# A change to a kernel

A Trainium2 kernel in raw Bass. Each change is traced through the code before it is run; then its result is given, and at the end why.

## The inputs

From the reference program:

~~~python
D_MODEL = 1024
BATCH = 1
SEQ = 256
DEPTH = 2
GRID_W = 64
CTX_LEN = 256
BLOCK = 128
EPS = 1e-6
ROPE_THETA = 10000.0
A_HEADS = 8
A_KV_HEADS = 2
A_HEAD_DIM = 128
A_Q = A_HEADS * A_HEAD_DIM
A_KV = A_KV_HEADS * A_HEAD_DIM
B_WIDTH = 512
B_CONV = 31
EVEN_IN = A_Q + 2 * A_KV + 2 * B_WIDTH
EVEN_OUT = A_Q + B_WIDTH
C_HEADS = 16
C_KV_HEADS = 2
C_HEAD_DIM = 64
C_WINDOW = 128
C_Q = C_HEADS * C_HEAD_DIM
C_KV = C_KV_HEADS * C_HEAD_DIM
D_INNER = 1024
D_HEAD_DIM = 64
D_HEADS = D_INNER // D_HEAD_DIM
D_STATE = 128
D_GROUPS = 2
D_CONV = 5
D_CHUNK = 128
D_XBC = D_INNER + 2 * D_GROUPS * D_STATE
ODD_CTX_LO = C_Q
ODD_CTX_HI = C_Q + 2 * C_KV + D_XBC + 2 * D_HEADS
ODD_IN = ODD_CTX_HI + D_INNER
ODD_OUT = C_Q + D_INNER
FFN_HIDDEN = -(-8 * D_MODEL // (3 * 256)) * 256
kernel_name = 'hybrid_prefix_diffusion_trunk'
~~~

The reference program's inputs, by name, type and shape:

~~~text
x: float32 [1, 256, 1024]
c: float32 [1, 1024]
ctx: float32 [1, 256, 1024]
c_ctx: float32 [1024]
mod_w: float32 [2, 1024, 6144]
mod_b: float32 [2, 6144]
norm1_g: float32 [2, 1024]
norm2_g: float32 [2, 1024]
ffn_w_in: float32 [2, 1024, 5632]
ffn_w_out: float32 [2, 2816, 1024]
ev_w_in: float32 [1, 1024, 2560]
ev_w_out: float32 [1, 1536, 1024]
ev_q_g: float32 [1, 128]
ev_k_g: float32 [1, 128]
ev_dw_w: float32 [1, 31, 512]
ev_dw_b: float32 [1, 512]
ev_cn_g: float32 [1, 512]
ev_cn_b: float32 [1, 512]
od_w_in: float32 [1, 1024, 3872]
od_w_out: float32 [1, 2048, 1024]
od_q_g: float32 [1, 64]
od_k_g: float32 [1, 64]
od_sink: float32 [1, 16]
od_conv_w: float32 [1, 5, 1536]
od_conv_b: float32 [1, 1536]
od_dt_bias: float32 [1, 2, 16]
od_A_log: float32 [1, 2, 16]
od_D: float32 [1, 16]
od_gnorm_g: float32 [1, 1024]
~~~

## The kernel

This version passes the check below. Parts that the changes do not touch are left out, as marked.

~~~python
import math
from contextlib import ExitStack
import numpy as np
import concourse.bass as bass
from concourse import mybir
F32 = mybir.dt.float32
F32R = mybir.dt.float32r
BF16 = mybir.dt.bfloat16
ALU = mybir.AluOpType
ACT = mybir.ActivationFunctionType
AX = mybir.AxisListType
P = 128
D = 1024
KD = D // P
LAT = 256
CTX = 256
T = LAT + CTX
TT = T // P
LT = LAT // P
# ... lines 20 to 27 left out
S_HEADS, S_HD, S_STATE, S_GROUPS, S_CONV = 16, 64, 128, 2, 5
S_INNER = S_HEADS * S_HD
XBC_T = (S_INNER + 2 * S_GROUPS * S_STATE) // P
FFN = 2816
HALF = (12, 10)
BC = 256
RAW_SLOTS = 4
# ... lines 35 to 92 left out
DWB, CNG, CNB, CVB, GNG, CVEC, AQG, AKG, CQG, CKG, CVW = 128, 132, 136, 140, 152, 160, 176, 177, 178, 179, 180
# ... lines 94 to 109 left out
def build_trunk(nc, a, out):
    with ExitStack() as ctx:
# ... lines 112 to 119 left out
        def region(size):
            start = place[0]
            place[0] += (size + 31) // 32 * 32
            assert place[0] <= base + room, (place[0], base + room)
            return start
        def view(name, shape, offset, dtype=F32):
            return nc.alloc_sbuf_tensor_at(name, [P] + list(shape), dtype, offset=offset)
        r_x, r_h, r_big = region(KD * T * 4), region(2 * KD * T * 4), region(2 * 12 * T * 4)
        r_raw, r_split = region(RAW_SLOTS * 8192), region(4 * 8192)
        r_const, r_misc = region(CONST_N * 4), region(29632)
        X = view("X", [KD, T], r_x)
# ... lines 131 to 142 left out
        vec = view("vec", [VEC_N], region(VEC_N * 4))
        cvec = view("cvec", [KD, 32], region(1024))
        mod = view("mod", [DEPTH, 48, 2], region(768))
        gain = view("gain", [4, KD, 2], region(256))
        rows = view("rows", [96], region(384))
        qsc = view("qsc", [TT, 16], region(256))
        r_sm = region(192)
# ... lines 150 to 157 stand in the diff
        vrow = view("vrow", [3, P], r_big)
        n_h = view("n_h", [4, T], r_misc)
        n_h0 = view("n_h0", [KD, T], r_misc)
# ... lines 161 to 191 left out
        stack = view("stack", [32], r_misc + 28672)
        dts = view("dts", [8, TT * 32], r_misc + 24576)
        dt_, da = dts[:, 6, :], dts[:, 7, :]
        XB = view("XB", [XBC_T, 2, LAT + S_CONV - 1], r_big)
        r_xc = r_big + 24960
        XC = view("XC", [10, T], r_xc)
# ... lines 198 to 222 stand in the diff
        f_gate = view("f_gate", [2, T], r_misc)
        f_h = view("f_h", [2, T], r_misc + 4096)
        otile = view("otile", [LT, D], r_h)
        def cst(name, lo=0, hi=None, p0=0, p1=P):
            s, n = CONST_COLS[name]
            return const[p0:p1, s + lo:s + (n if hi is None else hi)]
        acc = psum("acc", [P, 4, 512])
        pmod = psum("pmod", [P, 512])
        p5 = psum("p5", [P, 512])
        p67 = psum("p67", [P, 2, 512])
# ... lines 233 to 239 stand in the diff
                S[name] = sem(name)
            return S[name]
        raw_loaded = [s(f"raw_loaded{i}") for i in range(RAW_SLOTS)]
        hi_split, lo_split, block_done = s("hi_split"), s("lo_split"), s("block_done")
# ... lines 244 to 275 left out
        NW = lambda: sum(i[0] == "w" for i in stream)
        def add_ffn(l):
            FF.append((len(stream), NW()))
            for half, nt in enumerate(HALF):
                t0 = sum(HALF[:half])
# ... lines 281 to 298 left out
        C_OUT = NW()
# ... lines 300 to 302 left out
        stream += od_out_blocks[1:]
        add_ffn(1)
# ... lines 305 to 311 stand in the diff
        w_index = {r: n for n, r in enumerate(w_raw)}
        m_index = {r: n for n, r in enumerate(m_raw)}
        def raw_block(r, kt, cols=BC):
            return raw[:, r % RAW_SLOTS, 0:kt * cols].rearrange("p (k n) -> p k n", k=kt)
        def split_block(w, kt, cols=BC):
# ... lines 317 to 336 left out
        def _(sp):
            for t in range(0, TT, LT):
                src = (a["x"] if t < LT else a["ctx"])[0]
                sp.dma_start(xin[:, t:t + LT, :], src.rearrange("(t p) d -> p t d", p=P)).then_inc(s("x_loaded"), 16)
# ... lines 341 to 377 left out
            def load_ffn(l):
                r, w = FF[l]
                for half, nt in enumerate(HALF):
                    t0 = sum(HALF[:half])
# ... lines 382 to 430 left out
            sp.wait_ge(s("out_stored"), 16 * 2 * LT)
        def splitters(eng, kind):
            def split(w, it=None, parts=(0, 1)):
# ... lines 434 to 436 left out
                if kind == "hi":
                    eng.wait_ge(raw_loaded[r % RAW_SLOTS], at(16 * (r // RAW_SLOTS + 1), it, 16))
                    if w >= 2:
                        eng.wait_ge(block_done, at(w - 1, it, 4))
# ... lines 441 to 447 left out
                else:
                    for part in parts:
                        c0, c1 = ((0, 4 * cols), (4 * cols, n))[part]
                        eng.wait_ge(hi_split, at(2 * w + part + 1, it, 8))
                        nc.vector.tensor_tensor(w_lo[:, w % 2, c0:c1], raw[:, r % RAW_SLOTS, c0:c1],
                                                w_hi[:, w % 2, c0:c1].bitcast(F32), ALU.subtract).then_inc(lo_split, 1)
            return split
        def conv_C(i):
            if i < 10:
                return (XC[:, i, :].rearrange("p (s t) -> p s t", s=2), lambda tap: XB[:, i, :, tap:tap + LAT])
            return Cc[:, i - 10, :], lambda tap: XB[:, i, 0, tap:tap + LAT]
        LOW_DVE = (0, 1, 3, 5, 7)
# ... lines 460 to 466 stand in the diff
            return j + (j > 1)
        def cvw(tap, i):
# ... lines 469 to 496 left out
        def _(pool):
            step = Chain(pool, s("pool_step"))
            nc.gpsimd.memset(U[:, :, :, :], 0.0).then_inc(s("pads_A"), 1)
            for f in range(KD):
# ... lines 501 to 505 left out
                nc.gpsimd.tensor_tensor(Hlo[:, f, :], n_h0[:, f, :], Hhi[:, f, :].bitcast(F32), ALU.subtract)\
                    .then_inc(s("h_lo"), 1)
            pool.wait_ge(s("h_lo"), 3 * KD)
# ... lines 509 to 525 stand in the diff
            split = splitters(act, "hi")
            A = nc.scalar.activation
# ... lines 528 to 530 left out
            def square(n, f, t, updates=0):
# ... lines 532 to 537 left out
                A(n_sq[:, f % 2, 0:t], X[:, f, 0:t], ACT.Square).then_inc(s("sq_ready"), 1)
            for f in range(1, KD, 2):
                act.wait_ge(s("xT_done"), f + 1)
                A(X[:, f, :], acc[:, f % 4, :], ACT.Copy).then_inc(s("xT_act"), 1)
# ... lines 542 to 584 left out
            for n, (kind, _, _) in enumerate(blocksA):
# ... lines 586 to 603 left out
                if kind in ("k", "q"):
# ... lines 605 to 610 left out
                    A(QK[:, 2 * nk:2 * nk + 2, :], acc[:, lo:lo + 2, :], ACT.Copy,
                      scale=vec[:, g0:g0 + 1]).then_inc(read_act, 1)
# ... lines 613 to 617 left out
            A(qsc[:, :, :], p5[:, 0:P].rearrange("p (t h) -> p t h", t=TT)[:, :, 0:16], ACT.Sqrt, scale=1.0 / A_HD,
              bias=epsc[:, 0:1]).then_inc(s("qsc_root"), 1)
            def attention(layer, units, O_hi, tile_units, pr, prT, nk_of, qcol, at_end, sink=None, between=None):
# ... lines 621 to 625 left out
                def exp(u):
# ... lines 627 to 631 left out
                    A(pr[:, u % 3, c0 * P:T], sbank[u % 3][:, c0 * P:T], ACT.Exp, scale=qcol(u),
                      bias=sm[:, u % 3, 1:2], accum_out=sm[:, u % 3, 2:3]).then_inc(s("exp_done"), 1)
# ... lines 634 to 662 left out
            def conv_activation():
                split(A_OUT + 1)
                for n, i in enumerate(CONV_ORDER):
# ... lines 666 to 669 left out
                    step(A(yz[:, i % 2, :], yc[:, i, :], ACT.Silu, scale=vec[:, CNG + i:CNG + i + 1],
                           bias=vec[:, CNB + i:CNB + i + 1]))
# ... lines 672 to 722 left out
            nq = 0
# ... lines 724 to 731 left out
            for n, (kind, _, _) in enumerate(blocksC):
# ... lines 733 to 735 left out
                if n == 5:
# ... lines 737 to 740 left out
                    A(dts[:, 2, 0:32], ALOG, ACT.Exp).then_inc(s("spexp_ready"), 1)
# ... lines 742 to 751 left out
                act.wait_ge(block_done, w + n + 1)
                if kind == "x":
# ... lines 754 to 764 left out
                    else:
                        A(XB[:, 10:12, 0, 2:2 + LAT], acc[:, lo:lo + 2, 0:LAT], ACT.Copy).then_inc(read_act, 1)
                elif kind == "dt":
                    A(dtT[:, :], acc[:, lo, :], ACT.Copy).then_inc(read_act, 1)
                elif kind == "kv":
                    step(A(sqK, acc[:, lo, :].rearrange("p (s t) -> p s t", s=2), ACT.Square))
                    step(A(Kc[:, :], acc[:, lo, :], ACT.Copy, scale=vec[:, CKG:CKG + 1]))
                    A(vT[:, :], acc[:, lo + 1, :], ACT.Copy).then_inc(read_act, 1)
                elif kind == "q":
                    if nq >= 2:
                        act.wait_ge(s("aux_done"), 5 + nq)
                    step(A(sqQ[nq % 2], acc[:, lo:lo + 2, 0:LAT], ACT.Square))
                    A(Q[:, 2 * nq:2 * nq + 2, :], acc[:, lo:lo + 2, 0:LAT], ACT.Copy, scale=vec[:, CQG:CQG + 1])\
                        .then_inc(read_act, 1)
                    if nq == 0:
                        act.wait_ge(s("aux_done"), 6)
                        A(kroot, p5[:, :].rearrange("p (s t) -> p s t", s=2), ACT.Sqrt, scale=1.0 / C_HD, bias=epsc[:, 0:1])\
# ... lines 782 to 838 stand in the diff
                        act.wait_ge(s("yn_C"), f + 1)
                        A(mixC_hi[:, 8 + f, :], yN[:, f, :], ACT.Copy).then_inc(s("mixC_hi_done"), 1)
            def exp_pair(p):
# ... lines 842 to 845 left out
                for e in range(2):
                    h = 2 * tile + e
                    A(probC[:, p % 3, e, :], acc[:, 2 * (p % 2) + e, :], ACT.Exp, scale=qsc[:, t, h:h + 1],
                      bias=smC[:, p % 3, 1, e:e + 1], accum_out=smC[:, p % 3, 2, e:e + 1]).then_inc(s("expC_done"), 1)
                act.wait_ge(s("skC_ready"), p + 1)
                A(smC[:, p % 3, 3, :], smC[:, p % 3, 7, :], ACT.Exp).then_inc(s("sinkC_done"), 1)
            def out_hi_C(tile):
                act.wait_ge(s("pvC_done"), 2 * tile + 2)
                A(mixC_hi[:, tile, :], p5[:, 0:LAT], ACT.Copy).then_inc(s("o_hi"), 1)
            exp_pair(0)
            for p in range(PAIRS):
# ... lines 857 to 861 left out
                A(probTC[:, p % 2, :, :], p67[:, :, :], ACT.Copy).then_inc(s("pTC_copied"), 1)
# ... lines 863 to 870 left out
            act.wait_ge(s("oT_done1"), 4 * LT)
            A(otile[:, 1, 512:1024], OUT_BANK[1][1][:, :], ACT.Copy).then_inc(s("out_ready1"), 1)
        @block.vector
        def _(dve):
# ... lines 875 to 877 left out
            V_.memset(epsc[:, :], EPS).then_inc(s("cvec_zero"), 1)
# ... lines 879 to 883 left out
                    step(V_.tensor_tensor(both_parts[0:4, :], cst("ident", 0, 2, 0, 4), cst("ident", 2, 4, 0, 4), ALU.add))
# ... lines 885 to 1156 left out
            def conv_centre(u):
# ... lines 1158 to 1160 left out
                for i in {CONV_STATS + 3: (0, 1), CONV_STATS + 4: (2, 3)}.get(u, ()):
                    dve.wait_ge(s("mu_mm"), 1)
                    V_.scalar_tensor_tensor(out=yc[:, i, :], in0=pmod[:, :], scalar=-1.0 / B_WIDTH, in1=Y[:, i, :],
                                            op0=ALU.mult, op1=ALU.add).then_inc(s("yc_ready"), 1)
# ... lines 1165 to 1167 left out
            def conv_norm():
                split(A_OUT + 1)
                dve.wait_ge(s("lrs_spread"), 1)
                for i in CONV_ORDER:
                    V_.tensor_tensor(yc[:, i, :], yc[:, i, :], pmod[:, :], ALU.mult).then_inc(s("yn_ready"), 1)
                for n, i in enumerate(CONV_ORDER):
                    dve.wait_ge(s("mixA_hi"), n + 1)
                    V_.tensor_tensor(hid_lo[:, 8 + i, :], yz[:, i % 2, :], hid_hi[:, 8 + i, :].bitcast(F32),
                                     ALU.subtract).then_inc(s("mixA_lo"), 1)
            attention(0, hid_hi, hid_lo, prob, lambda u: (0, 4) if u % 4 < 2 else (2, 2),
                      lambda u: qsc[:, u % 4, u // 4:u // 4 + 1], conv_norm, between=conv_centre)
            def update(l, g0, pair, m, t, it=None, norm=0):
                for i in range(2):
                    if i and norm:
                        ins.then_inc(s("x_first"), 1)
                        dve.wait_ge(block_done, LAST[norm - 1])
# ... lines 1184 to 1193 left out
            def out_projection(w, l, t, first=0):
                for n, (pair, _) in enumerate(OUT_ORDER[l]):
                    if n >= first:
                        split(w + n + 1)
                    if n in (2, 3, 5):
                        dve.wait_ge(block_done, w + n + 1)
# ... lines 1200 to 1204 left out
            mod_copy(3)
            V_.tensor_copy(identB[:, :], cst("ident")).then_inc(s("maskB_ready"), 1)
# ... lines 1207 to 1212 stand in the diff
                hid = sum(HALF) // 2 * l
                for half, nt in enumerate(HALF):
                    R = FFN_READS[l][2 * half]
                    def up(w, q, it, pair, per, hi, lo):
                        split(w + q + 1, it)
                        dve.wait_ge(block_done, at(w + q + 1, it, 4))
# ... lines 1219 to 1223 left out
                        V_.tensor_tensor(lo, f_h[:, :, 0:t], hi.bitcast(F32), ALU.subtract).then_inc(s("hid_lo_done"), 1)
# ... lines 1225 to 1236 left out
                    if half == 0:
# ... lines 1238 to 1241 left out
                        with dve.Fori(0, 2) as it:
                            for q in range(4):
                                split(w + q + 2, it)
                                if q % 2:
                                    dve.wait_ge(block_done, at(w + q + 1, it, 4))
                                    update(l, G2, q // 2, 2 * (q // 2), t, it)
                    else:
                        for q in range(8):
# ... lines 1250 to 1254 left out
                            elif q % 2:
                                dve.wait_ge(block_done, w + q + 1)
                                update(l, G2, (q // 2) % 2, 2 * (q // 2), t)
                            if l == 1 and q == 6:
                                dve.wait_ge(s("oT_done0"), 4 * LT)
# ... lines 1260 to 1264 left out
            def softplus():
                dve.wait_ge(s("spexp_ready"), 1)
                DTR, e, z2, q, tmp = dts[:, 0, :], dts[:, 1, :], dts[:, 4, :], dts[:, 5, :], dts[:, 3, :]
                step(V_.tensor_scalar(tmp, e, 2.0, None, ALU.add))
# ... lines 1269 to 1272 left out
                for odd in (13, 11, 9, 7, 5, 3):
                    step(V_.scalar_tensor_tensor(out=q, in0=q, scalar=1.0 / odd, in1=z2, op0=ALU.add, op1=ALU.mult))
# ... lines 1275 to 1280 stand in the diff
                                        op1=ALU.mult).then_inc(s("da_ready"), 1)
# ... lines 1282 to 1288 stand in the diff
            def btok_copy(k):
                dve.wait_ge(s("bT_done"), k + 1)
                t = XS_TILES[2 * k]
                V_.tensor_copy(Btok[:, t:t + 2, :], (p6, p5)[k][:, :].rearrange("p (t n) -> p t n", t=2))\
                    .then_inc(s("btok_ready"), 1)
            def xw(n):
                t = SRC[n][0]
# ... lines 1296 to 1298 left out
                else:
                    dve.wait_ge(s("xs_act"), 4)
                    dve.wait_ge(s("xs_dve"), 4)
                    dve.wait_ge(s("xw_used"), n - 1)
                V_.tensor_tensor(XW[:, n % 2, :].rearrange("p (b h n) -> p b h n", b=4, h=4), by_head(XS[t]),
                                 head_cols(DW[:, n, :]), ALU.mult).then_inc(s("xw_ready"), 1)
# ... lines 1305 to 1322 left out
            for n, (kind, _, _) in enumerate(blocksC):
                if n:
                    split(w + n + 1)
                if n == 13:
                    dve.wait_ge(s("aux_done"), 10)
                    V_.tensor_copy(qrowC[:, 0:P], p7[0:16, 0:P])
                    V_.tensor_copy(qrowC[:, P:LAT], p7[32:48, 0:P]).then_inc(s("qrow_ready"), 1)
# ... lines 1330 to 1350 left out
                if n == 4:
                    dve.wait_ge(s("dtT_done"), 1)
                    dve.wait_ge(s("rows_loaded"), 64)
                    V_.tensor_tensor(dts[:, 0, :].rearrange("p (t h) -> p t h", t=TT),
                                     p7[:, 0:TT * 32].rearrange("p (t h) -> p t h", t=TT),
                                     DTB.unsqueeze(1).to_broadcast([P, TT, 32]), ALU.add).then_inc(s("dt_ready"), 1)
                if n == 7:
                    softplus()
                if n == 8:
                    conv_pair(5)
                    dve.wait_ge(s("aux_done"), 6)
# ... lines 1362 to 1368 left out
                        for e in range(2):
                            ins = V_.tensor_copy(K2[64 * e:64 * e + 64, g, :], Kc[64 * g:64 * g + 64, :])
# ... lines 1371 to 1376 stand in the diff
                    rope(Q[:, 2 * nq:2 * nq + 2, :], p6[:, :].rearrange("p (s t) -> p s t", s=2), ropeC, both(cst("cosC")),
# ... lines 1378 to 1413 stand in the diff
            def gate_y(b):
                dve.wait_ge(s("inter_mm"), 2 * b + 2)
                for i in range(2):
                    f = 2 * b + i
                    y = XC[:, f, 0:LAT]
# ... lines 1419 to 1440 stand in the diff
            def gated_norm(p):
                if p == 0:
                    dve.wait_ge(s("yrt_ready"), 1)
                    step(V_.reciprocal(yrs[:, :], yrs[:, :]))
                if p < 4:
                    for f in (2 * p, 2 * p + 1):
                        V_.scalar_tensor_tensor(out=yN[:, f, :], in0=XC[:, f, 0:LAT],
                                                scalar=vec[:, GNG + f:GNG + f + 1], in1=yrs[:, :], op0=ALU.mult,
                                                op1=ALU.mult).then_inc(s("yn_C"), 1)
                if 2 <= p < 6:
                    for f in (2 * p - 4, 2 * p - 3):
                        dve.wait_ge(s("mixC_hi_done"), f + 1)
                        V_.tensor_tensor(mixC_lo[:, 8 + f, :], yN[:, f, :], mixC_hi[:, 8 + f, :].bitcast(F32),
                                         ALU.subtract).then_inc(s("mixC_lo_done"), 1)
            def softmax_pairs(v, u):
# ... lines 1456 to 1471 left out
                if v is not None:
# ... lines 1473 to 1476 left out
                    V_.scalar_tensor_tensor(out=sv[:, 7, :], in0=sv[:, 5, :], scalar=-1.0, in1=SINK[:, heads2],
                                            op0=ALU.mult, op1=ALU.add).then_inc(s("skC_ready"), 1)
# ... lines 1479 to 1507 left out
        def _(pe):
            mm = nc.tensor.matmul
            ident = cst("ident")
            def T_(o, x, n=P):
                return nc.tensor.transpose(o, x, cst("ident", 0, n, 0, n))
# ... lines 1513 to 1591 left out
            def part_ready(w, part, it=None, per=0):
# ... lines 1593 to 1972 left out
            for n, (kind, _, _) in enumerate(blocksC):
# ... lines 1974 to 1983 left out
                elif kind == "dt":
# ... lines 1985 to 1992 left out
                    ins.then_inc(block_done, 1)
                elif n > 1:
# ... lines 1995 to 1997 left out
                    product([acc[:, lo + m, 0:t] for m in range(2)], w_h, w_l, H(t), KD,
                            upper=lambda: part_ready(w + n, 1)).then_inc(block_done, 1)
                if n == 3:
                    pe.wait_ge(read_act, C_READS[2][1])
                    pe.wait_ge(s("stack_ready"), 1)
# ... lines 2003 to 2009 left out
                if n == 8:
                    pe.wait_ge(s("mod_ready"), 5)
                    for t in range(TT):
                        ins = T_(pmod[:, t * P:(t + 1) * P], vT[:, t * P:(t + 1) * P])
                    ins.then_inc(s("vT_done"), 1)
                if n == 9:
# ... lines 2016 to 2027 stand in the diff
                    pe.wait_ge(s("ex_ready"), 1)
                    xs_turn(0)
# ... lines 2030 to 2053 left out
            for n in range(4):
                c, g = n // 2, n % 2
                ins = mm(pmod[:, n * P:(n + 1) * P], XC[:, 8 + g, c * P:(c + 1) * P], Cc[:, g, c * P:(c + 1) * P],
                         start=True, stop=True)
            ins.then_inc(s("cb_mm"), 1)
# ... lines 2059 to 2120 stand in the diff
                    pe.wait_ge(s("expC_done"), 2 * p - 2)
                for e in range(2):
                    rows_ = slice(64 * e, 64 * e + 64)
                    mm(acc[:, 2 * (p % 2) + e, :], Q[rows_, tile, t * P:(t + 1) * P], K2[rows_, tile // 4, :],
                       start=True, stop=False, skip_group_check=True)
# ... lines 2126 to 2138 left out
            def pv_pair(p):
# ... lines 2140 to 2143 left out
                for j in range(TT):
                    for e in range(2):
                        ins = mm(p5[64 * e:64 * e + 64, t * P:(t + 1) * P],
# ... lines 2147 to 2152 stand in the diff
                if p + 2 < PAIRS:
                    scores_pair(p + 2)
                for k in MOD_STEPS_C.get(p, ()):
# ... lines 2156 to 2165 left out
            ffn(1, LAT)
            out_turn(1)
SEG = [(b, c) for b in range(4) for c in range(2)]
# ... lines 2169 to 2179 stand in the diff
OUT_ORDER = ([(0, 0), (1, 0), (0, 1), (1, 1), (2, 0), (2, 1), (3, 0), (3, 1)],
             [(0, 1), (1, 1), (0, 0), (1, 0), (2, 1), (2, 0), (3, 1), (3, 0)])
CONV_ORDER = (2, 3, 0, 1)
# ... lines 2183 to 2206 left out
~~~

## The check

Each version is built for the chip and then run in the instruction-level simulator with its race detector on. The run must end, and the outputs must be finite and agree with the reference within bounds. A version can fail by a data race, a semaphore race, a deadlock, NaN or inf, wrong values, a read of memory that it has not written, or a refusal by the build. The simulator fills memory that was never written with NaN and refuses most reads of bytes that still belong to an earlier tile.

## Change 1, to the kernel above

~~~diff
--- before.py
+++ after.py
@@ -150,8 +150,8 @@
         sm, smC = view("sm", [3, 8], r_sm), view("smC", [3, 8, 2], r_sm)
         identB = view("identB", [P], region(256), BF16)
         maskB = view("maskB", [2, P], region(512), BF16)
-        ysum = view("ysum", [4], region(32))
-        epsc = view("epsc", [1], region(32))
+        small = view("small", [8], region(32))
+        ysum, epsc = small[:, 0:4], small[:, 4:5]
         DTB, ALOG, DSK, SINK = rows[:, 0:32], rows[:, 32:64], rows[:, 64:80], rows[:, 80:96]
         assert VEC_N == DWW + B_CONV * BT
         xin = view("xin", [TT, D], r_h)
@@ -198,25 +198,24 @@
         Cc = view("Cc", [S_GROUPS, LAT], r_xc + 10 * T * 4)
         HF = view("HF", [2, KD, T], r_h)
         XS = [HF[:, t // 2, 4 * (t % 2):4 * (t % 2) + 4, LAT:T] for t in range(TT)]
-        XDT = [[HF[:, c, 4 * d:4 * d + 4, 0:LAT] for d in range(2)] for c in range(LT)]
         state = view("state", [4, 2, 512], r_big)
         Btok = view("Btok", [TT, S_GROUPS * S_STATE], r_big + 12288)
         XW = view("XW", [2, S_INNER], r_big + 16384)
-        Cd = view("Cd", [4, 512], r_big + 16384)
         Dcol = view("Dcol", [KD], region(32))
         ysq = view("ysq", [2, LAT], r_misc + 24576 + 512)
         yN = view("yN", [KD, LAT], r_h + 20480)
         yrs = view("yrs", [LAT], r_h + 28672)
-        EX = view("EX", [8, 16], r_xc + 22528)
+        EX = view("EX", [14, 16], r_xc + 22528)
         DW = view("DW", [6, 16], r_xc + 22528 + 1024)
-        row_exp = X[0:16, 6:8, LAT:T]
-        row_store = nc.dram_tensor("row_store", (4, 16, P), F32).ap()
-        CD = [XC[:, 8, :], XC[:, 9, :]] + [Cd[:, i, :] for i in range(4)]
-        CB = X[:, :, LAT:LAT + P]
+        Xb = view("Xb", [KD, 2 * T], r_x, BF16)
+        rowF, rowG = Xb[:, 4, 2 * LAT:2 * T], Xb[:, 5, 2 * LAT:2 * T]
+        restF, restG = X[32:48, 6:8, LAT:T], X[0:16, 6:8, LAT:T]
+        sel = view("sel", [2, 16], region(64), BF16)
+        CB = X[:, 0:4, LAT:LAT + P]
         sqQ = [X[:, 2 * i:2 * i + 2, LAT:T] for i in range(2)]
         sqK = X[:, 4:6, LAT:T]
         kroot = X[:, 6:8, LAT:T]
-        qrowC = X[0:16, 4, LAT:T]
+        qrowC = X[0:16, 0, LAT:T]
         ropeC = modc[:, :].rearrange("p (s t) -> p s t", s=2)
         probC = view("probC", [3, 2, T], r_h)
         probTC = view("probTC", [2, 2, T], r_h + 12288)
@@ -233,7 +232,6 @@
         p6, p7 = p67[:, 0, :], p67[:, 1, :]
         sbank = [acc[:, 0, :], acc[:, 1, :], p7[:, :]]
         po = [p5, p6]
-        stbank = [acc[:, 0, :], acc[:, 1, :], acc[:, 2, :], acc[:, 3, :], p5[:, :], p6[:, :], pmod[:, :], p7[:, :]]
         S = {}
         def s(name):
             if name not in S:
@@ -305,7 +303,8 @@
         A_OUT = len(blocksA)
         LAST = (A_OUT + 8, C_IN, C_OUT + 8)
         idle = (C_OUT + 1) % 2 * 8192
-        rx = view("rx", [4, 512], r_split + idle)
+        from_w = view("from_w", [2, S_INNER], r_split + idle)
+        SCALED = {(0, 0): from_w[:, 0, :], (1, 0): from_w[:, 1, :], (1, 1): XW[:, 0, :], (0, 1): XW[:, 1, :]}
         seg = view("seg", [4, 512], r_split + 16384 + idle)
         w_raw = [r for r, i in enumerate(stream) if i[0] == "w"]
         m_raw = [r for r, i in enumerate(stream) if i[0] == "mod"]
@@ -460,7 +459,10 @@
         XS_BANK = (p5, pmod, p5, pmod, p7, p5, pmod, p7)
         ROT_BANK = (p6, p5)
         OUT_BANK = ((p5, p6), (p7, pmod))
-        RB = (p5, p6, p7)
+        RB = lambda q: (p5[:, :], p6, p7, acc[:, 3 if q < 12 else 1, :])[q % 4]
+        pssy = acc[:, 0, 0:LAT]
+        two = lambda x: x.rearrange("p (a n) -> p a n", a=2)
+        heads4 = lambda x: x.rearrange("p (h i) -> p h i", h=4)
         def xs_half(k):
             return XS[XS_TILES[k // 2]][:, 2 * (k % 2):2 * (k % 2) + 2, :]
         def x_block(j):
@@ -509,17 +511,8 @@
             nc.gpsimd.memset(XB[:, :, :, 0:2], 0.0).then_inc(s("pads_C"), 1)
             nc.gpsimd.memset(XB[:, :, :, 2 + LAT:4 + LAT], 0.0).then_inc(s("pads_C"), 1)
             pool.wait_ge(s("pads_C"), 2)
-            pool.wait_ge(block_done, C_OUT)
-            pool.wait_ge(s("da_ready"), 1)
-            for k, (b, c) in enumerate(SEG):
-                if k >= 2:
-                    pool.wait_ge(s("seg_mm"), k - 1)
-                for d in range(2):
-                    at_ = 32 * c + 16 * d + 4 * b
-                    nc.gpsimd.tensor_tensor(rx[:, (2 * k + d) % 4, :].rearrange("p (h i) -> p h i", h=4),
-                                            cst(("upto", "from")[d]).unsqueeze(1).to_broadcast([P, 4, P]),
-                                            dts[:, 7, at_:at_ + 4].unsqueeze(2).to_broadcast([P, 4, P]), ALU.mult)\
-                        .then_inc(s("rx_ready"), 1)
+            pool.wait_ge(s("aux_done"), 6)
+            nc.gpsimd.memset(Xb[:, 4:6, 2 * LAT:2 * T], 0.0).then_inc(s("parts_zero"), 1)
         @block.scalar
         def _(act):
             step = Chain(act, s("act_step"))
@@ -782,57 +775,50 @@
                             .then_inc(s("krt_ready"), 1)
                         act.wait_ge(s("vT_done"), 1)
                         A(Vc[:, :, :], pmod[:, :].rearrange("p (t n) -> p t n", t=TT), ACT.Copy).then_inc(s("v_ready"), 1)
+                        act.wait_ge(s("da_ready"), 1)
+                        step(A(dts[:, 1, 0:64], dts[:, 1, 0:64], ACT.Ln))
+                        A(dts[:, 1, 0:64], dts[:, 1, 0:64], ACT.Copy, scale=-1.0).then_inc(s("lnd_ready"), 1)
                     if nq == 2:
                         act.wait_ge(s("cum_mm"), 1)
                         act.wait_ge(s("k2_ready"), 1)
-                        A(row_exp, p5[0:16, :].rearrange("p (a n) -> p a n", a=2), ACT.Exp).then_inc(s("row_exp_ready"), 1)
-                        A(EX[:, :, :], pmod[:, 0:128].rearrange("p (n h) -> p n h", n=8), ACT.Exp)\
+                        act.wait_ge(s("parts_zero"), 1)
+                        A(rowF[0:16, :], p5[0:16, :], ACT.Copy).then_inc(s("part_ready"), 1)
+                        A(rowG[32:48, :], p5[32:48, :], ACT.Copy).then_inc(s("part_ready"), 1)
+                        A(EX[:, :, :], pmod[:, 0:224].rearrange("p (n h) -> p n h", n=14), ACT.Exp)\
                             .then_inc(s("ex_ready"), 1)
-                        act.wait_ge(s("row_exp_ready"), 1)
-                        for c in range(2):
-                            act.dma_start(row_store[2 * c:2 * c + 2, :, :].rearrange("d h i -> h d i"),
-                                          row_exp[:, c, :].rearrange("h (d i) -> h d i", d=2)).then_inc(s("row_stored"), 16)
+                    if nq == 3:
+                        act.wait_ge(s("rest_ready"), 2)
+                        A(two(rowF[32:48, :]), restF, ACT.Copy).then_inc(s("part_ready"), 1)
+                        A(two(rowG[0:16, :]), restG, ACT.Copy).then_inc(s("part_ready"), 1)
                     nq += 1
                 elif kind == "z":
                     f = 2 * (n - 12)
                     A(Z[:, f:f + 2, :], acc[:, lo:lo + 2, 0:LAT], ACT.Silu).then_inc(read_act, 1)
-            def rows_out(q):
-                (b, c), d = SEG[q // 2], q % 2
-                act.dma_start(CD[q % 6], row_store[2 * c + d, 4 * b:4 * b + 4, :].rearrange("h i -> (h i)")
-                              .partition_broadcast(P)).then_inc(s(f"cd_loaded{q % 6}"), 16)
             act.wait_ge(s("qsc_copied"), 1)
             A(qsc[:, 0:LT, :], qsc[:, 0:LT, :], ACT.Sqrt, scale=1.0 / C_HD, bias=epsc[:, 0:1]).then_inc(s("qsc_root"), 1)
-            act.wait_ge(s("row_stored"), 32)
             act.wait_ge(s("cb_mm"), 1)
-            rows_out(0)
-            rows_out(1)
+            A(CB, pmod[:, :].rearrange("p (n i) -> p n i", n=4), ACT.Copy).then_inc(s("cb_ready"), 1)
             for k in range(4):
                 act.wait_ge(s("xw_used"), (2, 2, 5, 5)[k])
-                A(state[:, k // 2 * 2, k % 2, :], stbank[k // 2 * 4 + k % 2], ACT.Copy).then_inc(s("state_act"), 1)
-            act.wait_ge(s("xw_used"), 6)
+                A(state[:, k // 2 * 2, k % 2, :], (acc[:, 0, :], acc[:, 1, :], p5[:, :], p6)[k], ACT.Copy)\
+                    .then_inc(s("state_act"), 1)
             def square_y(b):
                 for f in (2 * b, 2 * b + 1):
                     act.wait_ge(s("yg_ready"), f + 1)
                     if f >= 2:
                         act.wait_ge(s("ssy_mm"), f - 1)
                     A(ysq[:, f % 2, :], XC[:, f, 0:LAT], ACT.Square).then_inc(s("ysq_ready"), 1)
-            for q in range(2, 6):
-                rows_out(q)
-            for k in range(8):
-                act.wait_ge(s("seg_mm"), k + 1)
-                if k >= 2:
-                    act.wait_ge(s("intra_mm"), k - 1)
-                A(seg[:, (2 * k + 1) % 4, :], RB[k % 3][:, :], ACT.Exp).then_inc(s("decay_ready"), 1)
-                if 1 <= k < 6:
-                    act.wait_ge(s("inter_mm"), k)
-                    for q in (2 * k + 4, 2 * k + 5):
-                        rows_out(q)
-                if k % 2 == 1 and k > 1:
-                    square_y(k // 2 - 1)
+            for q in range(16):
+                act.wait_ge(s("seg_mm"), q + 1)
+                if q >= 4:
+                    act.wait_ge(s("intra_mm"), q // 2 - 1)
+                A(seg[:, q % 4, :], RB(q), ACT.Exp).then_inc(s("decay_ready"), 1)
+                if q % 4 == 3 and q > 3:
+                    square_y(q // 4 - 1)
             A(sm[:, 0, 7:8], epsc[:, 0:1], ACT.Sqrt)
             square_y(3)
             act.wait_ge(s("ssy_mm"), KD)
-            A(yrs[:, :], pmod[:, 0:LAT], ACT.Sqrt, scale=1.0 / S_INNER, bias=epsc[:, 0:1]).then_inc(s("yrt_ready"), 1)
+            A(yrs[:, :], pssy, ACT.Sqrt, scale=1.0 / S_INNER, bias=epsc[:, 0:1]).then_inc(s("yrt_ready"), 1)
             def gated_hi(p):
                 if 1 <= p <= 4:
                     for f in (2 * p - 2, 2 * p - 1):
@@ -1207,6 +1193,9 @@
             step(V_.tensor_tensor(stack[:, :], cst("ident", 0, 32), cst("ident", 32, 64), ALU.add))
             step(V_.tensor_tensor(stack[:, :], stack[:, :], cst("ident", 64, 96), ALU.add))
             V_.tensor_tensor(stack[:, :], stack[:, :], cst("ident", 96, 128), ALU.add).then_inc(s("stack_ready"), 1)
+            dve.wait_ge(s("stack_ready"), 1)
+            V_.tensor_copy(sel[:, 0, :], stack[:, 0:16]).then_inc(s("maskB_ready"), 1)
+            V_.tensor_scalar(sel[:, 1, :], stack[:, 0:16], -1.0, None, ALU.mult).then_inc(s("maskB_ready"), 1)
             V_.tensor_copy(maskB[:, :, :], cst("mask").rearrange("p (t n) -> p t n", t=2)).then_inc(s("maskB_ready"), 1)
             def ffn(l, t):
                 w = FF[l][1]
@@ -1275,6 +1264,7 @@
                 step(V_.scalar_tensor_tensor(out=q, in0=q, scalar=1.0, in1=e, op0=ALU.add, op1=ALU.mult))
                 step(V_.tensor_scalar(tmp, DTR, 0.0, None, ALU.max))
                 step(V_.scalar_tensor_tensor(out=dt_, in0=q, scalar=2.0, in1=tmp, op0=ALU.mult, op1=ALU.add))
+                step(V_.tensor_scalar(dts[:, 1, 0:64], dts[:, 6, 0:64], 1e-37, None, ALU.max))
                 by_tile = lambda x: x.rearrange("p (t h) -> p t h", t=TT)
                 V_.scalar_tensor_tensor(out=by_tile(da), in0=by_tile(dt_), scalar=-1.0,
                                         in1=dts[:, 2, 0:32].unsqueeze(1).to_broadcast([P, TT, 32]), op0=ALU.mult,
@@ -1282,7 +1272,7 @@
             dt_of = lambda t, d: dts[:, 6, 32 * t + 16 * d:32 * t + 16 * d + 16]
             by_head = lambda x: x.rearrange("p b (h n) -> p b h n", n=S_HD)
             head_cols = lambda x: x.rearrange("p (b h) -> p b h", b=4).unsqueeze(3).to_broadcast([P, 4, 4, S_HD])
-            SRC = ((2, 0, 0), (3, 0, 1), (0, 0, 6), (2, 1, 2), (3, 1, 3), (1, 1, 7))
+            SRC = ((2, 0, 2), (3, 0, 3), (0, 0, 0), (2, 1, 6), (3, 1, 7), (1, 1, 5))
             def xs_copy(k):
                 dve.wait_ge(s("xsT_done"), k + 1)
                 V_.tensor_copy(xs_half(k), XS_BANK[k][:, :].rearrange("p (b n) -> p b n", b=2)).then_inc(s("xs_dve"), 1)
@@ -1371,6 +1361,14 @@
                     ins.then_inc(s("k2_ready"), 1)
                 if n in (1, 3, 4, 5, 6):
                     conv_pair((1, 3, 4, 5, 6).index(n))
+                if n == 11:
+                    dve.wait_ge(s("part_ready"), 2)
+                    V_.tensor_tensor(restF, two(p5[0:16, :]), two(rowF[0:16, :]), ALU.subtract).then_inc(s("rest_ready"), 1)
+                    V_.tensor_tensor(restG, two(p5[32:48, :]), two(rowG[32:48, :]), ALU.subtract).then_inc(s("rest_ready"), 1)
+                if n == 12:
+                    dve.wait_ge(s("part_ready"), 4)
+                    V_.tensor_tensor(two(rowF[64:80, :]), restF, two(rowF[32:48, :]), ALU.subtract).then_inc(s("rows_ready"), 1)
+                    V_.tensor_tensor(two(rowG[64:80, :]), restG, two(rowG[0:16, :]), ALU.subtract).then_inc(s("rows_ready"), 1)
                 if 9 <= n <= 12:
                     nq = n - 9
                     dve.wait_ge(s("aux_done"), 7 + nq)
@@ -1378,36 +1376,34 @@
                          both(cst("sinC")))
             dve.wait_ge(s("bT_done"), 2)
             btok_copy(1)
-            dve.wait_ge(s("cb_mm"), 1)
-            dve.wait_ge(s("row_stored"), 32)
-            pcb = pmod[:, :].rearrange("p (n i) -> p n i", n=4)
-            for d, tri in ((0, "upto"), (1, "from")):
-                V_.tensor_tensor(CB[:, 4 * d:4 * d + 4, :], pcb, cst(tri).unsqueeze(1).to_broadcast([P, 4, P]),
-                                 ALU.mult).then_inc(s("cb_ready"), 1)
-            def xdt(c, d):
-                V_.tensor_tensor(by_head(XDT[c][d]), by_head(XS[c]), head_cols(dt_of(c, d)), ALU.mult)\
-                    .then_inc(s("xdt_ready"), 1)
             def join(k, used):
                 dve.wait_ge(s("state_act"), 2 * k)
                 dve.wait_ge(s("xw_used"), used)
                 to, frm = state[:, 2 * k - 1, :, :], state[:, 2 * k - 2, :, :]
                 step(V_.tensor_tensor(to.rearrange("p g (h n) -> p (g h) n", n=S_HD),
                                       frm.rearrange("p g (h n) -> p (g h) n", n=S_HD),
-                                      EX[:, 3 + k, :].unsqueeze(2).to_broadcast([P, S_HEADS, S_HD]), ALU.mult))
+                                      EX[:, 7 + k, :].unsqueeze(2).to_broadcast([P, S_HEADS, S_HD]), ALU.mult))
                 for g in range(2):
                     ins = V_.tensor_tensor(state[:, 2 * k - 1, g, :], state[:, 2 * k - 1, g, :],
-                                           stbank[4 * k - 2 + g], ALU.add)
+                                           (acc[:, 2, :], acc[:, 3, :], pmod[:, :], p7)[2 * k - 2 + g], ALU.add)
                 ins.then_inc(s("state_dve"), 1)
+            def scaled(n):
+                c, d = CHUNKS[n]
+                dve.wait_ge(s("across_mm"), n + 1)
+                V_.tensor_tensor(SCALED[c, d].rearrange("p (h n) -> p h n", n=S_HD),
+                                 acc[:, 2 * (n % 2):2 * (n % 2) + 2, :].rearrange("p a (h n) -> p (a h) n", n=S_HD),
+                                 EX[:, 10 + 2 * d + c, :].unsqueeze(2).to_broadcast([P, S_HEADS, S_HD]), ALU.mult)\
+                    .then_inc(s("scaled_ready"), 1)
             xw(2)
-            xdt(0, 0)
             xw(3)
-            xdt(0, 1)
             xw(4)
             join(1, 3)
+            scaled(0)
             xw(5)
-            xdt(1, 0)
-            xdt(1, 1)
+            scaled(1)
             join(2, 6)
+            scaled(2)
+            scaled(3)
             dve.wait_ge(s("qsc_root"), 2)
             step(V_.reciprocal(qsc[:, 0:LT, :], qsc[:, 0:LT, :]))
             step(V_.tensor_scalar(qsc[:, 0:LT, :], qsc[:, 0:LT, :], C_HD ** -0.5, None, ALU.mult))
@@ -1419,22 +1415,14 @@
                     step(V_.scalar_tensor_tensor(out=y, in0=y, scalar=Dcol[:, f:f + 1],
                                                  in1=acc[:, b, i * LAT:(i + 1) * LAT], op0=ALU.mult, op1=ALU.add))
                     V_.tensor_tensor(y, y, Z[:, f, :], ALU.mult).then_inc(s("yg_ready"), 1)
-            heads4 = lambda x: x.rearrange("p (h i) -> p h i", h=4)
+            dve.wait_ge(s("cb_ready"), 1)
             for k, (b, c) in enumerate(SEG):
-                dve.wait_ge(s("decay_ready"), k + 1)
-                both_ways = heads4(seg[:, (2 * k + 1) % 4, :])
-                for d in range(2):
-                    if d:
-                        dve.wait_ge(s("m_ready"), 2 * k + 1)
-                    V_.tensor_tensor(heads4(seg[:, (2 * k + d) % 4, :]), both_ways,
-                                     CB[:, 4 * d + 2 * c + b // 2, :].unsqueeze(1).to_broadcast([P, 4, P]), ALU.mult)\
-                        .then_inc(s("m_ready"), 1)
-                for d in range(2):
-                    q = 2 * k + d
-                    dve.wait_ge(s(f"cd_loaded{q % 6}"), 16 * (q // 6 + 1))
-                    V_.tensor_tensor(heads4(CD[q % 6]), heads4(CD[q % 6]),
-                                     Cc[:, b // 2, c * P:(c + 1) * P].unsqueeze(1).to_broadcast([P, 4, P]), ALU.mult)\
-                        .then_inc(s("cd_ready"), 1)
+                dve.wait_ge(s("decay_ready"), 2 * k + 2)
+                there, back = seg[:, 2 * k % 4, :], seg[:, (2 * k + 1) % 4, :]
+                step(V_.tensor_tensor(there, there, back, ALU.add))
+                V_.tensor_tensor(heads4(there), heads4(there),
+                                 CB[:, 2 * c + b // 2, :].unsqueeze(1).to_broadcast([P, 4, P]), ALU.mult)\
+                    .then_inc(s("m_ready"), 1)
                 if k % 2 == 0 and k:
                     gate_y(k // 2 - 1)
             gate_y(3)
@@ -2016,12 +2004,17 @@
                     pe.wait_ge(s("da_ready"), 1)
                     pe.wait_ge(s("v_ready"), 1)
                     da_of = lambda t, d: dts[:, 7, 32 * t + 16 * d:32 * t + 16 * d + 16]
+                    pe.wait_ge(s("lnd_ready"), 1)
                     for n_, (c, d) in enumerate(ROWS):
-                        mm(p5[0:16, n_ * P:(n_ + 1) * P], da_of(c, d), cst(("upto", "from")[d]), start=True, stop=True)
-                    for k, parts in enumerate(CUM):
-                        for i, (tri, t, d) in enumerate(parts):
-                            ins = mm(pmod[:, 16 * k:16 * k + 16], cst(tri), da_of(t, d), start=(i == 0),
-                                     stop=(i == len(parts) - 1))
+                        cols, here = slice(n_ * P, (n_ + 1) * P), 32 * c + 16 * d
+                        for p0 in (0, 32):
+                            mm(p5[p0:p0 + 32, cols], dts[:, 7, here:here + 32], cst(("upto", "from")[d]), start=True,
+                               stop=p0 == 0)
+                        mm(p5[32:64, cols], dts[:, 1, here:here + 32], cst("ident"), start=False, stop=True)
+                    by_tile = dts[:, 7, :].rearrange("p (t d h) -> p t d h", t=TT, d=2)
+                    for i, (tri, k, t0, t1, d, start, stop) in enumerate(CUM):
+                        ins = mm(pmod[:, 16 * k:16 * (k + t1 - t0)].rearrange("p (t h) -> p t h", h=16), cst(tri),
+                                 by_tile[:, t0:t1, d, :], start=start, stop=stop, skip_group_check=True)
                     ins.then_inc(s("cum_mm"), 1)
                 if n == 12:
                     pe.wait_ge(s("krt_ready"), 2)
@@ -2059,62 +2052,81 @@
             pe.wait_ge(read_act, after_C_in["act"])
             pe.wait_ge(read_dve, after_C_in["dve"])
             pe.wait_ge(s("btok_ready"), 2)
+            def across(n):
+                c, d = CHUNKS[n]
+                for g in range(2):
+                    ins = mm(acc[:, 2 * (n % 2) + g, :], Cc[:, g, c * P:(c + 1) * P], state[:, SEG_STATE[c, d], g, :],
+                             start=True, stop=True)
+                ins.then_inc(s("across_mm"), 1)
+            def decays(q):
+                (b, c), d = SEG[q // 2], q % 2
+                if q >= 4:
+                    pe.wait_ge(s("decay_ready"), q - 3)
+                if q == 15:
+                    pe.wait_ge(s("yg_ready"), 4)
+                n = 2 * c + d
+                mm(heads4(RB(q)), identB[:, :], maskB[:, 1 - d, :].unsqueeze(1).to_broadcast([P, 4, P]), start=True, stop=False)
+                mm(heads4(RB(q)), rowG[0:80, n * P:(n + 1) * P], sel[0:80, 1, 4 * b:4 * b + 4].unsqueeze(2).to_broadcast([80, 4, P]),
+                   start=False, stop=False)
+                for h in range(4):
+                    ins = mm(RB(q)[:, h * P:(h + 1) * P], sel[0:80, 0, 4 * b + h:4 * b + h + 1].to_broadcast([80, P]),
+                             rowF[0:80, n * P:(n + 1) * P], start=False, stop=h == 3)
+                ins.then_inc(s("seg_mm"), 1)
+            banks = [(acc[:, 0, :], acc[:, 1, :]), (acc[:, 2, :], acc[:, 3, :]), (p5[:, :], p6), (pmod[:, :], p7)]
             for n, (t, k, first, last) in enumerate(((2, 0, 1, 0), (3, 0, 0, 1), (0, 1, 1, 1), (2, 2, 1, 0), (3, 2, 0, 1),
                                                      (1, 3, 1, 1))):
                 pe.wait_ge(s("xw_ready"), n + 1)
                 if n == 5:
-                    pe.wait_ge(s("cb_ready"), 2)
+                    pe.wait_ge(s("cb_ready"), 1)
                     pe.wait_ge(s("xs_act"), 4)
                 for g in range(2):
-                    ins = mm(stbank[2 * k + g], Btok[:, t, g * P:(g + 1) * P], XW[:, n % 2, g * 512:(g + 1) * 512],
+                    ins = mm(banks[k][g], Btok[:, t, g * P:(g + 1) * P], XW[:, n % 2, g * 512:(g + 1) * 512],
                              start=bool(first), stop=bool(last))
                 ins.then_inc(s("xw_used"), 1)
-            def decays(k):
-                if k >= 3:
-                    pe.wait_ge(s("decay_ready"), k - 2)
-                for d in range(2):
-                    pe.wait_ge(s("rx_ready"), 2 * k + d + 1)
-                    ins = mm(RB[k % 3][:, :], cst(("after", "before")[d]), rx[:, (2 * k + d) % 4, :], start=(d == 0),
-                             stop=(d == 1))
-                ins.then_inc(s("seg_mm"), 1)
+                if n == 3:
+                    pe.wait_ge(s("state_act"), 2)
+                    across(0)
+            pe.wait_ge(s("state_dve"), 1)
+            across(1)
+            pe.wait_ge(s("state_act"), 4)
+            pe.wait_ge(s("rows_ready"), 2)
+            pe.wait_ge(s("maskB_ready"), 4)
+            decays(0)
+            decays(1)
+            pe.wait_ge(s("scaled_ready"), 1)
+            across(2)
+            pe.wait_ge(s("state_dve"), 2)
+            pe.wait_ge(s("scaled_ready"), 2)
+            across(3)
+            decays(2)
+            pe.wait_ge(s("scaled_ready"), 4)
+            decays(3)
             def sum_y(b):
                 for f in (2 * b, 2 * b + 1):
                     pe.wait_ge(s("ysq_ready"), f + 1)
-                    mm(pmod[:, 0:LAT], cst("ones"), ysq[:, f % 2, :], start=(f == 0), stop=(f == KD - 1))\
+                    mm(pssy, cst("ones"), ysq[:, f % 2, :], start=(f == 0), stop=(f == KD - 1))\
                         .then_inc(s("ssy_mm"), 1)
-            pe.wait_ge(s("state_act"), 4)
-            decays(0)
-            decays(1)
-            pe.wait_ge(s("state_dve"), 2)
-            decays(2)
             for k, (b, c) in enumerate(SEG):
-                if k < 2:
-                    pe.wait_ge(s("xdt_ready"), 2 * k + 2)
-                outs = [acc[64 * (h % 2):64 * (h % 2) + 64, b, h // 2 * LAT + c * P:h // 2 * LAT + (c + 1) * P]
-                        for h in range(4)]
+                pe.wait_ge(s("m_ready"), k + 1)
+                for h in range(4):
+                    ins = mm(acc[64 * (h % 2):64 * (h % 2) + 64, b, h // 2 * LAT + c * P:h // 2 * LAT + (c + 1) * P],
+                             XS[c][:, b, h * S_HD:(h + 1) * S_HD], seg[:, 2 * k % 4, h * P:(h + 1) * P],
+                             start=(c == 0 and h < 2), stop=False, skip_group_check=True)
+                ins.then_inc(s("intra_mm"), 1)
+                for q in (2 * k + 4, 2 * k + 5):
+                    if q < 16:
+                        decays(q)
                 for d in range(2):
-                    pe.wait_ge(s("m_ready"), 2 * k + d + 1)
-                    for h in range(4):
-                        ins = mm(outs[h], XDT[c][d][:, b, h * S_HD:(h + 1) * S_HD],
-                                 seg[:, (2 * k + d) % 4, h * P:(h + 1) * P],
-                                 start=(c == 0 and d == 0 and h < 2), stop=False, skip_group_check=True)
-                ins.then_inc(s("intra_mm"), 1)
-                if k + 3 < 8:
-                    decays(k + 3)
-                for d in range(2):
-                    pe.wait_ge(s("cd_ready"), 2 * k + d + 1)
-                    for h in range(4):
-                        hh = 4 * (b % 2) + h
-                        ins = mm(outs[h], state[:, SEG_STATE[(c, d)], b // 2, hh * S_HD:(hh + 1) * S_HD],
-                                 CD[(2 * k + d) % 6][:, h * P:(h + 1) * P], start=False, stop=(c == 1 and d == 1),
-                                 skip_group_check=True)
+                    for i in range(2):
+                        ins = mm(acc[:, b, i * LAT + c * P:i * LAT + (c + 1) * P],
+                                 SCALED[c, d][:, (2 * b + i) * P:(2 * b + i + 1) * P], cst("ident"), start=False,
+                                 stop=(c == 1 and d == 1), skip_group_check=True)
                 ins.then_inc(s("inter_mm"), 1)
                 if k % 2 == 1 and k > 1:
                     sum_y(k // 2 - 1)
             sum_y(3)
             pe.wait_ge(s("k2_ready"), 1)
             pe.wait_ge(s("yg_ready"), KD)
-            pe.wait_ge(s("maskB_ready"), 2)
             def scores_pair(p):
                 tile, t = p // 2, p % 2
                 if p >= 2:
@@ -2147,6 +2159,7 @@
                                  Vc[:, j, tile // 4 * C_HD:(tile // 4 + 1) * C_HD], probTC[:, p % 2, e, j * P:(j + 1) * P],
                                  start=(j == 0), stop=(j == TT - 1))
                 ins.then_inc(s("pvC_done"), 1)
+            pe.wait_ge(s("yrt_ready"), 1)
             scores_pair(0)
             scores_pair(1)
             for p in range(PAIRS):
@@ -2169,11 +2182,12 @@
 SEG_STATE = {(0, 0): 0, (1, 0): 1, (1, 1): 2, (0, 1): 3}
 ROWS = [(c, d) for c in range(2) for d in range(2)]
 XS_TILES = (2, 3, 0, 1)
+CHUNKS = ((0, 0), (1, 0), (1, 1), (0, 1))
 CUM = [
-    (("after", 2, 0), ("ones", 3, 0)), (("after", 3, 0),),
-    (("before", 2, 1),), (("before", 3, 1), ("ones", 2, 1)),
-    (("ones", 0, 0),), (("ones", 1, 1),),
-    (("after", 0, 0),), (("before", 1, 1),),
+    ("after", 0, 0, 4, 0, True, False), ("ones", 2, 3, 4, 0, False, True),
+    ("before", 4, 0, 4, 1, True, False), ("ones", 7, 2, 3, 1, False, True),
+    ("ones", 8, 0, 1, 0, True, True), ("ones", 9, 1, 2, 1, True, True),
+    ("upto", 10, 0, 2, 0, True, True), ("from", 12, 0, 2, 1, True, True),
 ]
 TAPS = ((0, 0), (0, 0), (4, 9), (5, 10), (4, 10), (5, 14), (5, 7), (4, 5), (4, 3), (3, 6))
 CONV_STATS = 22
~~~

### Trace

1. Hunks, in order.
   - Views: `ysum` and `epsc` merge into `small`.
   - Views: `XDT`, `Cd`, `CD`, `row_store` and `stbank` go. `EX` grows to 14 rows. `Xb`, `rowF`, `rowG`, `restF`, `restG` and `sel` appear. `CB` shrinks and `qrowC` moves to X tile 0.
   - `rx` becomes `from_w`, and `SCALED` also reuses `XW`. `RB` becomes four slots and `pssy` lies in acc bank 0.
   - Pool: the rx products go and a zero memset arrives.
   - ACT: Ln of dt, row parts, `CB` copy, 16 decay exps.
   - DVE: `sel`, clamp, rest and row parts, `scaled`, one product per segment.
   - PE: row and cumulative sums, `across`, `decays`, the intra and inter products, the `yrt_ready` wait.
   - Tables: `CHUNKS` and a new `CUM`.

2. Space. 64 bytes become 32 and `sel` adds 64, so growth is 32 bytes; the total cannot be formed. `EX` is 14*16*4 = 896 bytes, below `DW` at +1024. `from_w` is 8192 bytes, as `rx` was.

3. `CUM` indices. Rows 0-3 are `after` for t=0..3, with `ones` of t=3 added to row 2. Rows 4-7 are `before`, with t=2 added to row 7. `SRC` picks 2, 3, 0, 6, 7, 5, which are the former sums. `join` uses 7+k = 8, 9, and `scaled` uses 10+2d+c = 10..13. Does the second `start=True` in `pmod` damage rows 0-3? It clears bits over the bank and not data, as the Trainium skill's PSUM page states, and the row 2 addition has been issued by then. The row 7 addition finds its bits set.

4. Row sums. `here` reaches 48, so `dts[:, 1, here:here + 32]` reads up to column 80. Columns 64-79 still hold finite values from `softplus`, and land only in unused rows. Rows 0-15 of p5 hold F, and rows 32-47 hold F - ln dt. `lnd_ready` orders the Ln before PE.

5. Zeroing of `rowF` and `rowG`. Partitions 16-31 and 48-63 are read by `rowF[0:80]`; Pool's memset covers them, and ACT waits `parts_zero` before its parts. `aux_done` 6 frees the sqK bytes, since ACT waits the same count before the root. `sel` is zero on the unused rows. DVE writes 64:80 after `part_ready` 4, and PE waits `rows_ready` 2. `maskB_ready` now counts identB, two `sel` writes and maskB = 4, which PE awaits.
   Operands: `restF` and `rowF[32:48]` both start at 32; `restG` and `rowG[0:16]` both at 0. Each first subtraction has one PSUM input.

6. Decay sense. `rowG` with `sel[:, 1]` gives -G_j, and `rowF` with `sel[:, 0]` gives F_i, so exp gives decay times dt_j. The triangle comes from `maskB[:, 1 - d, :]`. The mask's contents are left out, so its orientation and diagonal cannot be confirmed.

7. p5's lifetime after the row sums. Writers: PE at n=9, ending in `cum_mm`. Readers: ACT at nq=2, `A(rowF[0:16, :], p5[0:16, :], ...)` and its twin; then, new, DVE at n=11: `V_.tensor_tensor(restF, two(p5[0:16, :]), ...)` and `two(p5[32:48, :])`, each incrementing `rest_ready`.
   The next writer is PE at n=12: `pe.wait_ge(s("krt_ready"), 2)`, `pe.wait_ge(s("ex_ready"), 1)`, `xs_turn(0)`. `XS_BANK` starts with p5, then pmod, so this turn is taken to write p5.
   Does `ex_ready` cover all readers? It follows both ACT part copies, so the former single reader engine is covered. It does not follow DVE's subtractions.

8. Other orders from DVE n=11 to PE n=12. `rest_ready` is waited only by ACT, at nq=3, after it has incremented `read_act` for that q block. PE's block 12 needs `lo_split` of w+12. DVE runs `split(w + n + 1)` at the top of n=11, before the subtractions, so that count does not cover them. z begins at n=12 and q is n=8..11, both evacuated by ACT. `krt_ready` gets one increment from ACT's root here; the other is left out. PE could also inherit an order from the release of p6 by the rope of nq=2, which DVE issues after the subtractions in n=11. Whether PE waits for that before `xs_turn(0)` lies in omitted lines. No printed line orders the two p5 reads before the transposes.

9. `qrowC` and `CB`. `qrowC` takes sqQ[0] bytes after `aux_done` 10. ACT writes `CB` after `qsc_copied`, by when qrowC has been consumed, and after `cb_mm`. PE's n=5 write of pmod waits `cb_ready`. Ordered.

10. `across` and `scaled`. across(0) takes acc 0-1 after `state_act` 2; across(1) takes acc 2-3 after `state_dve` 1; across(2) waits `scaled_ready` 1, across(3) waits 2. scaled(2) writes `XW[:, 0]` after join(2) waited `xw_used` 6. decays(0) and (1) use p5 and p6 after `state_act` 4; decays(2) uses p7 after `state_dve` 2; decays(3) uses acc 3 after `scaled_ready` 4. DVE's sequence join(1), scaled(0), xw(5), scaled(1), join(2) matches PE's, so no cycle shows.

11. The 16 decays. q=4 waits `decay_ready` 1 for p5, and its seg slot waits `intra_mm` 1. Middle, q=11: issued at k=3 into acc 3, before b=3 output starts at k=6. Last, q=15: issued at k=5 into acc 1, after `yg_ready` 4. DVE reaches that at k=4, which needs `decay_ready` 10 and `inter_mm` 4, the latter given by PE at k=3. No deadlock.

12. `pssy` in acc 0 while `gate_y(0)` reads the bank's upper half: could they collide? sum_y(0) runs at PE k=3 after `m_ready` 4. DVE increments that after the whole of gate_y(0), issued at k=2. Closed. Scores into acc 0 wait `yrt_ready`.

13. Weighing. The arithmetic and the late bank schedule hold. The one printed gap is p5: a second reader engine was added, and PE's turn into that bank still waits only for ACT. The skill's PSUM page treats same-bank access by two engines as a collision, and a detector needs only the missing order, not bad timing. The forecast is a data race between DVE's `restF`/`restG` reads and PE's `xs_turn(0)`, tempered by the omitted rope waits that could order them.

Verdict before the run: it fails with a data race (chance of passing: 45 in 100).

### Result

The version passed the check. It also gave the right result on a Trainium2 chip.

## Why change 1 passed

A near version read memory that it had not written, or went out of bounds:

~~~text
RuntimeError: Attempt to read data for sbuf tensor Xb_123 (id: 81) accessed memory that's potentially conflicting with
  - X_49 (line 126, 
~~~

From that version to this one:

~~~diff
--- before.py
+++ after.py
@@ -513,5 +513,5 @@
             pool.wait_ge(s("pads_C"), 2)
             pool.wait_ge(s("aux_done"), 6)
-            nc.gpsimd.memset(X[:, 4:6, LAT:T], 0.0).then_inc(s("parts_zero"), 1)
+            nc.gpsimd.memset(Xb[:, 4:6, 2 * LAT:2 * T], 0.0).then_inc(s("parts_zero"), 1)
         @block.scalar
         def _(act):
~~~

The riskiest place is partitions 16-31 and 48-63 of `rowF` and `rowG`. `decays` reads `rowG[0:80, ...]` and `rowF[0:80, ...]` whole, but ACT writes only partitions 0-15 and 32-47, and DVE only 64-79. The other 32 partitions hold only what Pool wrote: `nc.gpsimd.memset(Xb[:, 4:6, 2 * LAT:2 * T], 0.0)`.

`Xb` is a bf16 alias of `X`. `2 * LAT:2 * T` covers bytes 1024 to 2048 of each tile's row, the same bytes as `X[:, 4:6, LAT:T]`. The near version zeroed them under the name `X`, and its message says a read of `Xb` met bytes "potentially conflicting with" `X`. The rule comes from that message, and the simulator holds most reads to it: bytes read through a view must last have been written through that view's tensor, even where the address and the zeros agree. The failing instruction is not named; likely it is the first product in `decays` over 80 partitions, since the earlier reads take parts that ACT had rewritten through `Xb`.

Order holds as well: ACT waits `parts_zero` before its first part, and PE waits `rows_ready` 2. Moving `qrowC` to tile 0 and cutting `CB` to `X[:, 0:4, ...]` keeps their later `X` accesses off tiles 4 and 5.

This version passed on the chip; no chip run of the near one is shown, and by address its zeros are the same.

The trace in hindsight. Steps 7 and 8 produced the wrong forecast. They rightly saw that `ex_ready` does not cover DVE's `two(p5[0:16, :])` reads, but step 8 itself listed two further orders that could reach PE, the second `krt_ready` increment and the release of p6 by `rope`, and step 13 still counted an order not seen as an order missing. The run reported no race on p5, so the passing version does not show this fault; the printed code does not show which line orders it.

Step 5 reached the right memset and closed on coverage and order: "Pool's memset covers them, and ACT waits `parts_zero` before its parts". It assumed that writing the bytes is enough and did not compare names. The view line `Xb = view("Xb", [KD, 2 * T], r_x, BF16)` beside `X = view("X", [KD, T], r_x)`, and the memset through `Xb`, would have shown both the danger and its answer. The mask orientation left open in step 6 is borne out by the correct values. The other counts recompute.

To carry over. When a change lays a second view over a live tensor and reads whole partition ranges through it, list which instruction wrote each partition and under which tensor's name, padding included.
